# A change to a kernel

A Trainium2 kernel in raw Bass. Each change is traced through the code before it is run; then its result is given, and at the end why.

## The inputs

From the reference program:

~~~python
D_MODEL = 2048
BATCH = 1
SEQ = 256
DEPTH = 1
HEAD_DIM = 128
N_HEADS = D_MODEL // HEAD_DIM
MOBA_HEADS = N_HEADS // 2
NSA_HEADS = N_HEADS - MOBA_HEADS
NSA_KV_GROUPS = 2
NSA_REP = NSA_HEADS // NSA_KV_GROUPS
MOBA_WIDTH = MOBA_HEADS * HEAD_DIM
NSA_WIDTH = NSA_HEADS * HEAD_DIM
NSA_KV_WIDTH = NSA_KV_GROUPS * HEAD_DIM
NSA_N_GATES = 3 * NSA_HEADS
IN_COLS = 4 * MOBA_WIDTH + 2 * NSA_WIDTH + 6 * NSA_KV_WIDTH + NSA_N_GATES
MOBA_BLOCK = 256
MOBA_TOPK = 3
MOBA_Q_CHUNK = 32
CMP_BLOCK = 32
CMP_STRIDE = 16
CMP_HIDDEN = 2 * HEAD_DIM
SEL_BLOCK = 64
SEL_TOPK = 8
WINDOW = 512
NSA_Q_CHUNK = 64
ROPE_THETA = 10000.0
EPS = 1e-6
kernel_name = 'hybrid_moba_nsa_layer'
_drawn_inputs = setup_inputs
def setup_inputs(seed: int = 0) -> dict:
    key = jax.random.key(seed)
    ks = jax.random.split(key, 13)
    f32 = jnp.float32
    def nrm(k, shape, fan_in):
        return jax.random.normal(k, shape, f32) * (fan_in ** -0.5)
    x = jax.random.normal(ks[0], (BATCH, SEQ, D_MODEL), f32)
    positions = jnp.broadcast_to(jnp.arange(SEQ, dtype=jnp.int32)[None, :], (BATCH, SEQ))
    w_in = nrm(ks[1], (DEPTH, D_MODEL, IN_COLS), D_MODEL)
    g_norm = 1.0 + 0.01 * jax.random.normal(ks[2], (DEPTH, D_MODEL), f32)
    pe_ck = 0.1 * jax.random.normal(ks[3], (DEPTH, CMP_BLOCK, HEAD_DIM), f32)
    pe_cv = 0.1 * jax.random.normal(ks[4], (DEPTH, CMP_BLOCK, HEAD_DIM), f32)
    w_ck1 = nrm(ks[5], (DEPTH, CMP_BLOCK * HEAD_DIM, CMP_HIDDEN), CMP_BLOCK * HEAD_DIM)
    w_ck2 = nrm(ks[6], (DEPTH, CMP_HIDDEN, HEAD_DIM), CMP_HIDDEN)
    w_cv1 = nrm(ks[7], (DEPTH, CMP_BLOCK * HEAD_DIM, CMP_HIDDEN), CMP_BLOCK * HEAD_DIM)
    w_cv2 = nrm(ks[8], (DEPTH, CMP_HIDDEN, HEAD_DIM), CMP_HIDDEN)
    g_out_moba = 1.0 + 0.01 * jax.random.normal(ks[9], (DEPTH, MOBA_WIDTH), f32)
    g_out_nsa = 1.0 + 0.01 * jax.random.normal(ks[10], (DEPTH, NSA_WIDTH), f32)
    w_out = nrm(ks[11], (DEPTH, D_MODEL, D_MODEL), D_MODEL)
    g_final = 1.0 + 0.01 * jax.random.normal(ks[12], (D_MODEL,), f32)
    return {'x': x, 'positions': positions, 'w_in': w_in, 'g_norm': g_norm,
            'pe_ck': pe_ck, 'pe_cv': pe_cv, 'w_ck1': w_ck1, 'w_ck2': w_ck2,
            'w_cv1': w_cv1, 'w_cv2': w_cv2, 'g_out_moba': g_out_moba,
            'g_out_nsa': g_out_nsa, 'w_out': w_out, 'g_final': g_final}
def setup_inputs(seed=0):
    import zlib
    import numpy as np
    out = dict(_drawn_inputs(seed))
    spreads = {}
    factors = {'g_norm': 4.292,
     'pe_ck': 7.078,
     'g_out_moba': 64.0,
     'g_out_nsa': 64.0,
     'g_final': 33.851,
     'pe_cv': 7.803}
    for name, (base, spread) in spreads.items():
        noise = np.random.default_rng([zlib.crc32(name.encode()), seed]).standard_normal(out[name].shape)
        drawn = base * np.exp(spread * noise) if base else spread * noise
        out[name] = jnp.asarray(drawn.astype(out[name].dtype))
    for name, factor in factors.items():
        out[name] = (out[name] * factor).astype(out[name].dtype)
    return out
~~~

## The kernel

This version passes the check below. Parts that the changes do not touch are left out, as marked.

~~~python
import concourse.bass as bass
from concourse import mybir
from contextlib import ExitStack
S, D, P, HD = 256, 2048, 128, 128
MT = S // P
KT = D // P
NH = 8
HW = NH * HD
CW = 512
UK = 4
UPC = KT // UK
HPC = CW // HD
NG, NGATE = 2, 24
NCMP, CL, CS, CH = 15, 32, 16, 256
SCALE = HD ** -0.5
EPS = 1e-6
NEG = -3.0e38
# ... lines 18 to 24 left out
CHUNKS = [("kc", COL_KC, 0), ("kv", COL_KS, 0), ("kv", COL_KW, 1), ("nq", COL_NQ, 0), ("nq", COL_NQ + CW, 1),
          ("mq", COL_MQ, 0), ("mk", COL_MK, 0), ("mv", COL_MV, 0), ("mq", COL_MQ + CW, 1),
          ("mk", COL_MK + CW, 1), ("mv", COL_MV + CW, 1),
          ("z", COL_MZ, 0), ("z", COL_MZ + CW, 1), ("z", COL_NZ, 2), ("z", COL_NZ + CW, 3)]
NC = len(CHUNKS)
NPROJ = NC * UPC
# ... lines 31 to 33 left out
PAIRS = [(11, 12), (13, 14), (NC + 2, NC + 3)]
# ... lines 35 to 41 left out
def stream():
# ... lines 43 to 63 left out
    for c, g in OUT_UNITS[:-1]:
        plain(NC + c, g)
    a, b = PAIRS[2]
    ring.append(("early", 2))
    plain(NC + OUT_UNITS[-1][0], OUT_UNITS[-1][1])
# ... lines 69 to 74 left out
UNITS, RING = stream()
NU = len(UNITS)
# ... lines 77 to 96 left out
    return slot - 2 if 60 <= slot < 65 else ROUNDED_AT.get(slot)
OUT_SLOT = [OUT_DONE[0], OUT_DONE[1] + 1, OUT_DONE[2]]
SQUARES_SLOT = [OUT_DONE[0] + 1, None, OUT_DONE[2]]
RAW, SPL = 3, 3
FIRST = 3
HH, LH, HL = 0, 1, 2
ORDER_0 = [(HH, 0, 0), (LH, 0, 0), (HH, 0, 1), (LH, 0, 1), (HL, 0, 0), (HL, 0, 1), (HH, 1, 0), (HL, 1, 0), (HH, 1, 1), (HL, 1, 1),
           (LH, 1, 0), (LH, 1, 1), (HH, 0, 2), (LH, 0, 2), (HH, 1, 2), (HL, 0, 2), (LH, 1, 2), (HL, 1, 2), (HH, 0, 3), (LH, 0, 3),
           (HH, 1, 3), (LH, 1, 3), (HL, 0, 3), (HL, 1, 3)]
ORDER_N = [(HH, m, k) for m in range(MT) for k in range(UK)] + [(LH, m, k) for m in range(MT) for k in range(UK)] + \
# ... lines 107 to 112 stand in the diff
ROPED = ("kv", "mq", "mk")
def act_reads(i):
    return sum(ACT_READS[k] for k in KINDS[:i + 1])
def dve_reads(i):
    return sum(DVE_READS[k] for k in KINDS[:i + 1])
def rope_sums(i):
    return 2 * sum(k in ROPED for k in KINDS[:i + 1])
Q_RAW, Q_MQ, Q_MK = 0, [8, 0], [12, 4]
Q_COS, Q_SIN = 8, 9
TRIG_SLOT = 14
# ... lines 123 to 183 left out
def build_layer(nc, x, positions, inv_freq, w_in, g_norm, pe_ck, pe_cv, w_ck1, w_ck2, w_cv1, w_cv2,
# ... lines 185 to 187 left out
    with ExitStack() as ctx:
        def sb(name, shape, dt=F32):
            return ctx.enter_context(nc.sbuf_tensor(name, shape, dt))
        def sem(name):
            return ctx.enter_context(nc.semaphore(name))
        xo = sb("xo", [P, MT, D])
        xT_hi, xT_lo = sb("xT_hi", [P, KT, S], F32R), sb("xT_lo", [P, KT, S], F32R)
        ymT_hi, ymT_lo = sb("ymT_hi", [P, NH, S], F32R), sb("ymT_lo", [P, NH, S], F32R)
        w_raw = sb("w_raw", [P, RAW, UK, CW])
        w_hi, w_lo = sb("w_hi", [P, SPL, UK, CW], F32R), sb("w_lo", [P, SPL, UK, CW], F32R)
        Q = sb("Q", [P, 16, S])
        k_hi, k_lo = sb("k_hi", [P, NG, 2, S], F32R), sb("k_lo", [P, NG, 2, S], F32R)
        q_hi, q_lo = ymT_hi, ymT_lo
        acc = Q[:, 0:16, :].rearrange("p a b -> p (a b)").rearrange("p (m d) -> p m d", m=MT)
        KV8 = sb("KV8", [P, D + CS])
        g_fin = KV8[:, 0:D]
        kvpe = KV8[:, 0:D].rearrange("p (v h g t) -> p v h g t", v=2, h=2, g=NG)
        mv = KV8[:, 0:D].rearrange("p (m c) -> p m c", m=MT)
        nv = sb("nv", [P, 2, MT, 2 * HD])
        rope_a, rope_b = sb("rope_a", [P, MT, CW]), sb("rope_b", [P, MT, CW])
        raw_e = sb("raw_e", [P, MT, CW])
        junk = raw_e[:, :, :].rearrange("p m c -> p (m c)").bitcast(BF16)
        prob = sb("prob", [P, 2, 4 * P])
        w2 = prob[:, 0, :].rearrange("p (v t d) -> p v t d", v=2, t=2)
        pT = sb("pT", [P, 2, 512])
# ... lines 213 to 215 left out
        ident = sb("ident", [P, P])
        mask = sb("mask", [P, 3 * P])
        cmask = sb("cmask", [P, MT, 3 * CS])
        mxc, sumc = sb("mxc", [P, MT, HPC]), sb("sumc", [P, MT, HPC])
# ... lines 220 to 222 left out
        ccols = sb("ccols", [P, 96])
        invf, pos_i, pos_f = sb("invf", [P, HALF]), sb("pos_i", [P, MT], I32), sb("pos_f", [P, MT])
        rope_c, rope_s = sb("rope_c", [P, MT, HD]), sb("rope_s", [P, MT, HD])
        squares = rope_c[:, :, :].rearrange("p m d -> p (m d)").bitcast(BF16)
        ssx, rstd, nrstd = sb("ssx", [P, MT]), sb("rstd", [P, MT]), sb("nrstd", [P, MT])
        half_c = sb("half_c", [P, MT])
        mx, sums, coef = sb("mx", [P, 2, 2]), sb("sums", [P, 2, 2]), sb("coef", [P, 2, 2])
        nmx = sb("nmx", [P, 2, 2])
        wv = sb("wv", [P, 2 * CW])
        wg = wv[:, 0:CW].rearrange("p (k c) -> p k c", k=KT)
        sel = sb("sel", [P, 32])
        gate = sb("gate", [P, MT, NGATE])
        gates_of = gate[:, :, :].rearrange("p m (h b) -> p m h b", b=3)
        hid_e, hidT = sb("hid_e", [P, 2, TP]), sb("hidT", [P, 2, 2, TP])
        kcT, vpad = sb("kcT", [P, TP]), wv[:, CW:2 * CW].rearrange("p (h d) -> p h d", h=HPC)
        blk_b11 = sb("blk_b11", [P, 2, CW])[:, :, :]
        blk_b12 = nv[:, :, :, :].rearrange("p a m c -> p (a m c)").rearrange("p (k c) -> p k c", k=2)
        blk_b22, blk_b21 = raw_e[:, :, :], wv[:, :].rearrange("p (k c) -> p k c", k=2)
        xs = raw_e[:, :, :].rearrange("p m c -> p (m c)").rearrange("p (m k t) -> p m k t", m=MT, k=UK)
        xs_hi, xs_lo = [q[:, :, 0:P].rearrange("p (m k) t -> p m k t", m=MT) for q in (q_hi, q_lo)]
        mid_c1, mid_c3 = [rope_b[:, 0, :], KV8[:, 0:CW]], [rope_b[:, 1, :], KV8[:, CW:2 * CW]]
# ... lines 244 to 250 stand in the diff
        b_s, b_o, b_t, b_p = bank("b_s"), bank("b_o"), bank("b_t"), bank("b_p")
        half_banks = [[b_s, proj_b[1][0]], [b_o, proj_b[1][1]]]
        cmp_banks = [b_p, b_t]
        x_in = [sem(f"x_in{q}") for q in range(5)]
        first_in = [sem(f"first_in{n}") for n in range(FIRST * UK)]
        raw_in = [sem(f"raw_in{i}") for i in range(RAW)]
        ck_in = [sem(f"ck_in{i}") for i in range(2)]
        grow_in, crow_in, trig_in, wg_in, w2_in = sem("grow_in"), sem("crow_in"), sem("trig_in"), sem("wg_in"), sem("w2_in")
        acc_in, gfin_in, out_in = sem("acc_in"), sem("gfin_in"), sem("out_in")
        ident_ok, consts_ok, pool_step = sem("ident_ok"), sem("consts_ok"), sem("pool_step")
        sel_ok, xlo_even, rstd_ok, rope_sum, y_done = sem("sel_ok"), sem("xlo_even"), sem("rstd_ok"), sem("rope_sum"), sem("y_done")
        rstdy_ok, rstdf_ok = sem("rstdy_ok"), sem("rstdf_ok")
        crow_pad = sem("crow_pad")
        eq_hi, eq_lo, lq_hi, lk_hi = sem("eq_hi"), sem("eq_lo"), sem("lq_hi"), sem("lk_hi")
        nq_parts, nq_rot, nq_hi, nq_lo, kv_hi = sem("nq_parts"), sem("nq_rot"), sem("nq_hi"), sem("nq_lo"), sem("kv_hi")
        x0_hi, x0_lo, x1_hi, x1_lo, xg_early = sem("x0_hi"), sem("x0_lo"), sem("x1_hi"), sem("x1_lo"), sem("xg_early")
        gmul, pad_ok, cmask_ok = sem("gmul"), sem("pad_ok"), sem("cmask_ok")
        cs_done, cs_out, ct_done, cs_read, pc_shift, pc_exp, pc_ready = sem("cs_done"), sem("cs_out"), sem("ct_done"), sem("cs_read"), sem("pc_shift"), sem("pc_exp"), sem("pc_ready")
        pcT_done, pcT_out = sem("pcT_done"), sem("pcT_out")
        crows_T, x_round, unit_used, t_round = sem("crows_T"), sem("x_round"), sem("unit_used"), sem("t_round")
        ck_used, ck_sum, ck2_done = sem("ck_used"), sem("ck_sum"), sem("ck2_done")
        gates_done, gates_sum, last_done = sem("gates_done"), sem("gates_sum"), sem("last_done")
        scores_done, pt_done, pv_done, y_round = sem("scores_done"), sem("pt_done"), sem("pv_done"), sem("y_round")
        hi_ready, xhi_done, sq_done, trig_act = sem("hi_ready"), sem("xhi_done"), sem("sq_done"), sem("trig_act")
        act_read, ck_exp, ck2_out, gate_exp = sem("act_read"), sem("ck_exp"), sem("ck2_out"), sem("gate_exp")
        first_hi, quarters_ok, exp_done, pt_out, y_sq = sem("first_hi"), sem("quarters_ok"), sem("exp_done"), sem("pt_out"), sem("y_sq")
        yhi_done, fin_sq, fin_act = sem("yhi_done"), sem("fin_sq"), sem("fin_act")
        cols_ok, xg_done, lo_ready, dve_read = sem("cols_ok"), sem("xg_done"), sem("lo_ready"), sem("dve_read")
        dve_step, trig_arg, tables_ok = sem("dve_step"), sem("trig_arg"), sem("tables_ok")
        hid_ready, first_lo, gates_ok, xlo_odd = sem("hid_ready"), sem("first_lo"), sem("gates_ok"), sem("xlo_odd")
        s_read, negmax_ok, prob_ready, o_out = sem("s_read"), sem("negmax_ok"), sem("prob_ready"), sem("o_out")
        y_scaled, yg_done, ylo_done, ssf_ok, fin_dve = sem("y_scaled"), sem("yg_done"), sem("ylo_done"), sem("ssf_ok"), sem("fin_dve")
        t_out = sem("t_out")
# ... lines 284 to 290 stand in the diff
            q, m = r // 2, r % 2
            return Q[:, q * UK:(q + 1) * UK, m * P:(m + 1) * P]
        def unit_src(u):
            c, g = UNITS[u]
            if c < NC:
                col = CHUNKS[c][1]
                src = w_in[0, g * UK * P:(g + 1) * UK * P, col:col + CW]
            else:
                src = w_out[0, g * UK * P:(g + 1) * UK * P, (c - NC) * CW:(c - NC + 1) * CW]
            return src.rearrange("(k p) c -> p k c", p=P)
# ... lines 301 to 307 left out
        def late(kind, m):
            tok = slice(m * P, (m + 1) * P)
# ... lines 310 to 319 left out
        def block_split(p, n):
            r = RING_NO[("early", "middle", "late")[min(n // 2, 2)], p] % SPL
            ks = slice(2, 4) if n in (1, 3, 5) else slice(0, 2)
# ... lines 323 to 325 left out
        def mid_bank(p, i):
            return proj_b[PAIRS[p][0] % 2][(1, 0, 1, 1)[i]]
        def mid_copy(p, i):
            if p == 2:
                return (rope_b[:, 0, :], rope_b[:, 1, :], prob[:, 0, :], prob[:, 1, :])[i]
            return (mid_c1[p], rope_a[:, 1, :], rope_a[:, 0, :], mid_c3[p])[i]
        @block.sync
        def _(sp):
            def x_quarter(q):
                sp.dma_start(xo[:, :, q * CW:(q + 1) * CW],
                             x[0, :, q * CW:(q + 1) * CW].rearrange("(m p) c -> p m c", p=P)).then_inc(x_in[q], 16)
# ... lines 337 to 355 left out
            sp.dma_start(xo[:, 0, 0:CW], x[0, 0:P, 0:CW]).then_inc(x_in[0], 16)
            first_unit(0, [0, 1])
            sp.dma_start(xo[:, 1, 0:CW], x[0, P:2 * P, 0:CW]).then_inc(x_in[4], 16)
# ... lines 359 to 372 left out
            def block(p, n):
                c, k0 = PAIRS[p][(1, 0, 0, 1)[n]], (0, 0, 2, 2)[n]
                w, col = (w_in, CHUNKS[c][1]) if c < NC else (w_out, (c - NC) * CW)
                sp.dma_start((blk_b11, blk_b12, blk_b22, blk_b21)[n],
                             w[0, k0 * P:(k0 + 2) * P, col:col + CW].rearrange("(k p) c -> p k c", p=P)).then_inc(blk_in[n], 16)
            for u in range(RAW, NU):
# ... lines 379 to 410 left out
                if u == 56:
                    sp.wait_ge(scores_done, len(JOBS))
                    sp.wait_ge(mid_done, 6)
                    sp.dma_start(acc, x[0].rearrange("(m p) c -> p m c", p=P)).then_inc(acc_in, 16)
                if u == 60:
                    sp.wait_ge(dve_read, dve_reads(NC - 1))
                    sp.dma_start(g_fin, g_final.rearrange("(a d) -> a d", a=1).to_broadcast([P, D])).then_inc(gfin_in, 16)
            for m in range(MT):
                for c, done, n in ((2, fin_dve, 1), (0, fin_act, 1), (1, fin_act, 2), (3, fin_dve, 2)):
                    sp.wait_ge(done, 2 * m + n)
                    cols = slice(c * CW, (c + 1) * CW)
                    sp.dma_start(out[0, m * P:(m + 1) * P, cols], acc[:, m, cols]).then_inc(out_in, 16)
            sp.wait_ge(out_in, 64 * MT)
        @block.gpsimd
        def _(pool):
# ... lines 426 to 443 left out
            nc.gpsimd.memset(KV8[:, D:], 0.0).then_inc(sel_ok, 1)
            for r in (2, 4, 6):
                q = r // 2
                pool.wait_ge(xhi_done, x_steps(r))
                ks = slice(q * UK, (q + 1) * UK)
                nc.gpsimd.tensor_tensor(xT_lo[:, ks, 0:P], x_buf(r), xT_hi[:, ks, 0:P].bitcast(F32), ALU.subtract).then_inc(xlo_even, 1)
            pool.wait_ge(sq_done, 2)
            link(nc.gpsimd.tensor_scalar(ssx[:, :], ssx[:, :], 1.0 / D, EPS, ALU.mult, ALU.add))
            nc.gpsimd.tensor_tensor(rstd[:, :], ssx[:, :], half_c[:, :], ALU.pow).then_inc(rstd_ok, 1)
            pool.wait_ge(rstd_ok, 1)
            nc.gpsimd.tensor_scalar(nrstd[:, :], rstd[:, :], -1.0, None, ALU.mult).then_inc(rstd_ok, 1)
            for i, kind in enumerate(KINDS[:NC]):
                if kind == "nq":
                    n = CHUNKS[i][2]
                    for m in range(MT):
                        pool.wait_ge(nq_parts, 3 * (2 * n + m + 1))
                        nc.gpsimd.tensor_tensor(rope_a[:, m, :], rope_a[:, m, :], rope_b[:, m, :], ALU.add).then_inc(nq_rot, 1)
# ... lines 461 to 468 left out
                if kind in ROPED:
                    w = 2 * HD if kind == "kv" else CW
                    for m in range(MT):
                        pool.wait_ge(dve_read, dve_reads(i - 1) + 2 * (m + 1))
                        nc.gpsimd.tensor_tensor(rope_a[:, m, 0:w], rope_a[:, m, 0:w], rope_b[:, m, 0:w],
                                                ALU.add).then_inc(rope_sum, 1)
                elif kind == "z":
                    n = CHUNKS[i][2]
                    z = (rope_a, rope_b)[n % 2]
                    if n == 0:
                        pool.wait_ge(o_out, 2 * NH)
                    for m in range(MT):
                        pool.wait_ge(z_ok, 2 * n + m + 1)
                        nc.gpsimd.tensor_tensor(xo[:, m, n * CW:(n + 1) * CW], xo[:, m, n * CW:(n + 1) * CW],
                                                z[:, m, :], ALU.mult).then_inc(y_done, 1)
                    if n % 2:
                        h = n // 2
                        pool.wait_ge(y_sq, 4 * (h + 1))
                        link(nc.gpsimd.tensor_tensor(rstdy[:, h, :], ssy[:, h, :, 0], ssy[:, h, :, 1], ALU.add))
                        link(nc.gpsimd.tensor_scalar(rstdy[:, h, :], rstdy[:, h, :], 1.0 / HW, EPS, ALU.mult, ALU.add))
                        nc.gpsimd.tensor_tensor(rstdy[:, h, :], rstdy[:, h, :], half_c[:, :], ALU.pow).then_inc(rstdy_ok, 1)
            pool.wait_ge(gfin_in, 16)
            for c in range(3):
                for m in range(MT):
                    pool.wait_ge(fin_sq, 2 * c + m + 1)
                    nc.gpsimd.tensor_tensor(acc[:, m, c * CW:(c + 1) * CW], acc[:, m, c * CW:(c + 1) * CW],
                                            g_fin[:, c * CW:(c + 1) * CW], ALU.mult).then_inc(gmul, 1)
            for m in range(MT):
                one = slice(m, m + 1)
                pool.wait_ge(ssf_ok, m + 1)
                nc.gpsimd.tensor_tensor(rstdf[:, one], ssf[:, m, 3:4], half_c[:, one], ALU.pow).then_inc(rstdf_ok, 1)
        @block.tensor
        def _(pe):
            def transpose4(bank_, srcs, done):
                for n, src in enumerate(srcs):
                    last = nc.tensor.transpose(bank_[:, n * P:(n + 1) * P], src, ident[:, :])
                last.then_inc(done, 1)
            def x_round_(r):
# ... lines 507 to 516 left out
                else:
                    transpose4((b_t, b_p)[r % 2], srcs, x_round)
            def three_products(dst, a_hi, a_lo, b_hi, b_lo, first, last, goes_on=False):
                nc.tensor.matmul(dst, a_hi, b_hi, start=first, stop=False, skip_group_check=goes_on)
                nc.tensor.matmul(dst, a_hi, b_lo, start=False, stop=False, skip_group_check=goes_on)
                return nc.tensor.matmul(dst, a_lo, b_hi, start=False, stop=last, skip_group_check=goes_on)
            def operands(u, m, k):
                c, g = UNITS[u]
                if c < NC:
                    row, sh, sl = g * UK + k, xT_hi, xT_lo
                else:
                    row, sh, sl = (g * UK + k, ymT_hi, ymT_lo) if g < 2 else ((g - 2) * UK + k, xT_hi, xT_lo)
                tok = slice(m * P, (m + 1) * P)
                wh, wl = split_of(u)
                return proj_b[c % 2][m][:, :], sh[:, row, tok], sl[:, row, tok], wh[:, k, :], wl[:, k, :]
            def bank_free(c):
                if c >= 2:
                    pe.wait_ge(act_read, act_reads(c - 2))
                    pe.wait_ge(dve_read, dve_reads(c - 2))
            def first_product(u, kind, m, k):
                dst, x_hi, x_lo, w_hi_, w_lo_ = operands(u, m, k)
                if kind == HH:
# ... lines 539 to 546 left out
                    return nc.tensor.matmul(dst, x_hi, w_hi_, start=u == 0 and k == 0, stop=False)
                if kind == LH:
# ... lines 549 to 552 left out
                    return nc.tensor.matmul(dst, x_lo, w_hi_, start=False, stop=False)
# ... lines 554 to 557 left out
                return nc.tensor.matmul(dst, x_hi, w_lo_, start=False, stop=u == UPC - 1 and k == UK - 1)
# ... lines 559 to 564 left out
            def unit(u):
# ... lines 566 to 568 left out
                if c >= NC:
# ... lines 570 to 575 left out
                for m in range(MT):
                    for k in range(UK):
                        last = three_products(*operands(u, m, k), g == 0 and k == 0, g == UPC - 1 and k == UK - 1, c in PAIR_OF)
                last.then_inc(unit_used, 1)
            def unit_rows(u, m):
                pe.wait_ge(lo_ready, u - FIRST + 1)
                for k in range(UK):
                    last = three_products(*operands(u, m, k), False, False, True)
                return last
            def seven(p, name):
# ... lines 586 to 592 left out
                wh, wl = block_split(p, n)
                dst = proj_b[PAIRS[p][bank_no // 2] % 2][bank_no % 2][:, :]
                for k in range(2):
                    last = three_products(dst, xh[:, k, :], xl[:, k, :], wh[:, k, :], wl[:, k, :], new and k == 0, k == 1, not new)
# ... lines 597 to 608 left out
                a, b = PAIRS[p]
                pe.wait_ge(mid_out, 4 * p + 3)
                seven(p, "P7").then_inc(mid_done, 1)
                bank_free(b)
                seven(p, "P2")
                pe.wait_ge(mid_out, 4 * p + 4)
                unit_rows(UNIT_NO[a, 1], 1).then_inc(unit_used, 1)
                seven(p, "P4").then_inc(unit_used, 1)
            def last_chunk():
                for m in range(MT):
# ... lines 619 to 626 stand in the diff
                no = ROUND_NO[slot]
                if slot > CMP_SCORE_SLOT[1]:
                    pe.wait_ge(cs_read, 2)
                if slot > CMP_T_SLOT[1]:
                    pe.wait_ge(pcT_out, 2)
                if no:
                    pe.wait_ge(t_out, no)
                else:
                    pe.wait_ge(cols_ok, 2)
                if kind == "kc":
                    pe.wait_ge(act_read, act_reads(i - 1) + which + 1)
                    srcs = [raw_e[:, which, h * HD:(h + 1) * HD] for h in range(HPC)]
                elif kind == "kv":
                    pe.wait_ge(rope_sum, rope_sums(i))
                    srcs = [rope_a[:, m, g * HD:(g + 1) * HD] for g in range(NG) for m in range(MT)]
# ... lines 642 to 647 left out
                else:
                    pe.wait_ge(rope_sum, rope_sums(i - 1) + which[1] + 1)
                    srcs = [rope_a[:, which[1], h * HD:(h + 1) * HD] for h in range(HPC)]
                transpose4(b_t, srcs, t_round)
# ... lines 652 to 702 left out
            def scores(j):
# ... lines 704 to 707 left out
                if kind == "nsa":
                    g, m = h // HPC, b
                    pe.wait_ge(nq_lo, 2 * (g + 1))
                    tok = slice(m * P, (m + 1) * P)
                    keys = [k[:, g, :, 0:(m + 1) * P] for k in (k_hi, k_lo)]
                    dst = b_s[:, 0:width(j)].rearrange("p (b t) -> p b t", b=2)
                    last = three_products(dst, q_hi[:, h, tok], q_lo[:, h, tok], *keys, True, True)
                else:
# ... lines 716 to 719 left out
                    last = three_products(b_s[:, P:3 * P], q_hi[:, h, P:S], q_lo[:, h, P:S], k_hi[:, h % HPC // 2, h % 2, :],
# ... lines 721 to 782 left out
            def y_round_(r):
# ... lines 784 to 793 left out
                transpose4((b_t, b_s, b_p, b_o)[n % 4], [xo[:, m, half * HW + (hg * HPC + h) * HD:half * HW + (hg * HPC + h + 1) * HD]
                                   for h in range(HPC)], y_round)
            def keep_busy(n, tile):
                for _ in range(n):
                    nc.tensor.matmul(proj_b[1][1][:, 0:P], tile, tile, start=True, stop=True)
# ... lines 799 to 850 left out
        def _(act):
# ... lines 852 to 865 left out
            def x1_hi_(half):
                act.wait_ge(x_round, 3 + half)
                act.wait_ge(cols_ok, 1)
                for k in (2 * half, 2 * half + 1):
                    nc.scalar.activation(xT_hi[:, k, P:S], early_src(1, k), ACT.Copy, scale=ccols[:, k:k + 1]).then_inc(x1_hi, 1)
            def early_x_g(r):
                act.wait_ge((x0_lo, x1_lo)[r], UK)
                for k in range(UK):
                    nc.scalar.activation(x_buf(r)[:, k, :], early_src(r, k), ACT.Copy, scale=ccols[:, k:k + 1]).then_inc(xg_early, 1)
            def evac(i):
# ... lines 876 to 881 left out
                for m in range(MT):
                    b = proj_b[i % 2][m]
                    if kind == "kv":
                        act.wait_ge(dve_read, dve_reads(i - 1) + 2 * (m + 1))
                    if kind in ("kc", "nq"):
                        nc.scalar.activation(raw_e[:, m, :], b[:, :], ACT.Copy, scale=rstd[:, m:m + 1]).then_inc(act_read, 1)
                    elif kind == "kv":
                        nc.scalar.activation(nv[:, n, m, :], b[:, 2 * HD:4 * HD], ACT.Copy, scale=rstd[:, m:m + 1]).then_inc(act_read, 1)
                    elif kind == "mv":
                        nc.scalar.activation(mv[:, m, n * CW:(n + 1) * CW], b[:, :], ACT.Copy, scale=rstd[:, m:m + 1]).then_inc(act_read, 1)
# ... lines 892 to 895 left out
            def ys_round():
                act.wait_ge(xs_ok, 2)
                act.wait_ge(unit_used, used(UNIT_NO[NC - 1, 2]))
# ... lines 899 to 909 left out
            def mid_out_(p, i):
# ... lines 911 to 925 left out
                nc.scalar.activation(mid_copy(p, i), mid_bank(p, i)[:, :], ACT.Copy, scale=rstd[:, m:m + 1]).then_inc(mid_out, 1)
            def silu(i):
                n = CHUNKS[i][2]
                for m in range(MT):
                    act.wait_ge(dve_read, dve_reads(i - 1) + m + 1)
                    z = (rope_a, rope_b)[n % 2][:, m, :]
                    nc.scalar.activation(z, z, ACT.Silu).then_inc(z_ok, 1)
            def round_out(slot):
# ... lines 934 to 937 left out
                if kind == "trig":
# ... lines 939 to 942 left out
                    nc.scalar.activation(Q[HALF:HD, Q_SIN, :], sn, ACT.Copy, scale=-1.0).then_inc(t_out, 1)
                    return
                if kind == "kv":
                    nc.scalar.activation(k_hi[:, :, which, :], b_t[:, :].rearrange("p (g t) -> p g t", g=NG), ACT.Copy).then_inc(kv_hi, 1)
                    return
                else:
                    n, m = which
                    first = {"raw": Q_RAW + 4 * n, "mq": Q_MQ[n], "mk": Q_MK[n]}[kind]
                    dst = Q[:, first:first + HPC, m * P:(m + 1) * P]
# ... lines 952 to 957 left out
                nc.scalar.activation(dst, src, ACT.Copy).then_inc(t_out, 1)
            def q_round(slot):
                _, (n, m), _ = ROUNDS[slot]
                act.wait_ge(nq_rot, 2 * n + m + 1)
                nc.scalar.activation(q_hi[:, HPC * n:HPC * (n + 1), m * P:(m + 1) * P], by_head(rope_a, m), ACT.Copy).then_inc(nq_hi, 1)
# ... lines 963 to 966 left out
            def exps(j):
                act.wait_ge(negmax_ok, j + 1)
                b = j % 2
                for n, (c0, c1) in enumerate(parts(j)):
                    last = nc.scalar.activation(prob[:, b, c0:c1], prob[:, b, c0:c1], ACT.Exp, bias=nmx[:, b, n:n + 1],
                                                scale=SCALE, accum_out=sums[:, b, n:n + 1])
# ... lines 973 to 981 left out
            def cmp_exp(n):
                act.wait_ge(pc_shift, n + 1)
                nc.scalar.activation(pc, pc, ACT.Exp, scale=SCALE).then_inc(pc_exp, 1)
# ... lines 985 to 994 left out
            def hidden_exp(kv):
                act.wait_ge(ck_sum, kv + 1)
                nc.scalar.activation(hid_e[:, :, :], b_p[:, 2 * kv * TP:2 * (kv + 1) * TP].rearrange("p (a n) -> p a n", a=2),
                                     ACT.Exp, scale=-1.0).then_inc(ck_exp, 1)
# ... lines 999 to 1008 left out
            def y_squares(n):
                for m in range(MT):
# ... lines 1011 to 1013 left out
                    nc.scalar.activation(squares, xo[:, m, n * CW:(n + 1) * CW], ACT.Square,
                                         accum_out=ssy[:, n // 2, m, n % 2:n % 2 + 1]).then_inc(y_sq, 1)
            def y_hi(r):
                half, hg, m = r
                dst = (ymT_hi, xT_hi)[half]
# ... lines 1019 to 1023 left out
            def final_squares(c, m):
                act.wait_ge(dve_read, dve_reads(NC + c - 1) + m + 1)
                act.wait_ge(*((fin_sq, 2 * c + m) if c + m else (y_sq, 8)))
                nc.scalar.activation(squares, acc[:, m, c * CW:(c + 1) * CW], ACT.Square,
                                     accum_out=ssf[:, m, c:c + 1]).then_inc(fin_sq, 1)
# ... lines 1029 to 1040 left out
            for slot in range(NSLOT):
# ... lines 1042 to 1081 left out
                if slot == 2:
                    for q in range(5):
                        act.wait_ge(x_in[q], 16)
                    for m in range(MT):
                        if m:
                            act.wait_ge(sq_done, m)
                        nc.scalar.activation(junk, xo[:, m, :], ACT.Square, accum_out=ssx[:, m:m + 1]).then_inc(sq_done, 1)
# ... lines 1089 to 1122 left out
                if slot == GATE_SLOT + 1:
                    act.wait_ge(gates_sum, 1)
                    for m in range(MT):
                        nc.scalar.activation(gate[:, m, :], b_o[:, 384 + m * 32:384 + m * 32 + NGATE], ACT.Exp,
                                             scale=nrstd[:, m:m + 1]).then_inc(gate_exp, 1)
# ... lines 1128 to 1135 left out
            for m in range(MT):
                act.wait_ge(rstdf_ok, m + 1)
                for c in range(2):
                    a = acc[:, m, c * CW:(c + 1) * CW]
                    nc.scalar.activation(a, a, ACT.Copy, scale=rstdf[:, m:m + 1]).then_inc(fin_act, 1)
        @block.vector
        def _(dve):
# ... lines 1143 to 1147 left out
            def lo(u):
                dve.wait_ge(hi_ready, u - FIRST + 1)
                wh, wl = split_of(u)
                nc.vector.tensor_tensor(wl, w_raw[:, u % RAW], wh.bitcast(F32), ALU.subtract).then_inc(lo_ready, 1)
# ... lines 1152 to 1156 left out
            def x_g(r):
# ... lines 1158 to 1160 left out
                nc.vector.tensor_tensor(x_buf(r), (b_t, b_p)[m][:, :].rearrange("p (k t) -> p k t", k=UK), g, ALU.mult).then_inc(xg_done, 1)
            def x0_hi_(half):
                dve.wait_ge(x_round, half + 1)
                ks = slice(2 * half, 2 * half + 2)
                nc.vector.tensor_tensor(xT_hi[:, ks, 0:P], half_banks[0][half][:, 0:2 * P].rearrange("p (k t) -> p k t", k=2),
                                        ccols[:, ks].unsqueeze(2).to_broadcast([P, 2, P]), ALU.mult).then_inc(x0_hi, 1)
            def x0_lo_(ks):
                for k in ks:
                    dve.wait_ge(x0_hi, k // 2 + 1)
                    nc.vector.scalar_tensor_tensor(xT_lo[:, k, 0:P], half_banks[0][k // 2][:, k % 2 * P:(k % 2 + 1) * P], ccols[:, k:k + 1],
                                                   xT_hi[:, k, 0:P].bitcast(F32), ALU.mult, ALU.subtract).then_inc(x0_lo, 1)
            def x1_lo_(ks):
                for k in ks:
                    dve.wait_ge(x1_hi, 2 * (k // 2) + 2)
                    nc.vector.scalar_tensor_tensor(xT_lo[:, k, P:S], half_banks[1][k // 2][:, k % 2 * P:(k % 2 + 1) * P], ccols[:, k:k + 1],
                                                   xT_hi[:, k, P:S].bitcast(F32), ALU.mult, ALU.subtract).then_inc(x1_lo, 1)
# ... lines 1177 to 1183 left out
            def angles():
# ... lines 1185 to 1187 left out
                for m in range(MT):
                    link(nc.vector.tensor_scalar(trig[:, 0, m * HALF:(m + 1) * HALF], invf[:, :], pos_f[:, m:m + 1], None, ALU.mult))
                link(nc.vector.tensor_scalar(n, ang, INV_2PI, MAGIC, ALU.mult, ALU.add))
                link(nc.vector.tensor_scalar(n, n, MAGIC, None, ALU.subtract))
                link(nc.vector.scalar_tensor_tensor(r, n, -C1, ang, ALU.mult, ALU.add))
                link(nc.vector.scalar_tensor_tensor(r, n, -C2, r, ALU.mult, ALU.add))
                link(nc.vector.scalar_tensor_tensor(r, n, -C3, r, ALU.mult, ALU.add))
                link(nc.vector.tensor_scalar(r, r, PI, -PI, ALU.min, ALU.max))
                link(nc.vector.scalar_tensor_tensor(c, r, -1.0, r, ALU.mult, ALU.max))
                nc.vector.tensor_scalar(c, c, -1.0, 1.5707963267948966, ALU.mult, ALU.add).then_inc(trig_arg, 2)
            def tables():
                dve.wait_ge(trig_act, 2)
                dve.wait_ge(rstd_ok, 1)
                for m in range(MT):
                    sn, cs = trig[:, m, 0:HALF], trig[:, m, HALF:HD]
                    nc.vector.tensor_scalar(rope_c[:, m, 0:HALF], cs, rstd[:, m:m + 1], None, ALU.mult).then_inc(tables_ok, 1)
                    nc.vector.tensor_scalar(rope_c[:, m, HALF:HD], cs, rstd[:, m:m + 1], None, ALU.mult).then_inc(tables_ok, 1)
                    nc.vector.tensor_scalar(rope_s[:, m, 0:HALF], sn, rstd[:, m:m + 1], -1.0, ALU.mult, ALU.mult).then_inc(tables_ok, 1)
                    nc.vector.tensor_scalar(rope_s[:, m, HALF:HD], sn, rstd[:, m:m + 1], None, ALU.mult).then_inc(tables_ok, 1)
            def rope(i):
# ... lines 1208 to 1215 left out
                for m in range(MT):
                    b = proj_b[i % 2][m][:, 0:nh * HD]
# ... lines 1218 to 1220 left out
                    nc.vector.tensor_tensor(rope_a[:, m, 0:nh * HD].rearrange("p (h d) -> p h d", h=nh), heads, cosb,
                                            ALU.mult).then_inc(dve_read, 1)
                    sinb = rope_s[:, m, :].rearrange("p (a d) -> p a d", a=2).unsqueeze(1).to_broadcast([P, nh, 2, HALF])
                    nc.vector.tensor_tensor(rope_b[:, m, 0:nh * HD].rearrange("p (h a d) -> p h a d", h=nh, a=2),
                                            halves[:, :, ::-1, :], sinb, ALU.mult).then_inc(dve_read, 1)
            def nq_rope(slot):
# ... lines 1227 to 1230 left out
                raw, tok = Q[:, Q_RAW + HPC * n:Q_RAW + HPC * (n + 1), m * P:(m + 1) * P], slice(m * P, (m + 1) * P)
                nc.vector.tensor_tensor(by_head(rope_a, m), raw, Q[:, Q_COS, tok].unsqueeze(1).to_broadcast([P, HPC, P]),
                                        ALU.mult).then_inc(nq_parts, 1)
                for to, of in ((slice(0, HALF), slice(HALF, HD)), (slice(HALF, HD), slice(0, HALF))):
                    nc.vector.tensor_tensor(by_head(rope_b, m)[to], raw[of],
                                            Q[of, Q_SIN, tok].unsqueeze(1).to_broadcast([HALF, HPC, P]), ALU.mult).then_inc(nq_parts, 1)
            def q_residual(slot):
                _, (n, m), _ = ROUNDS[slot]
                dve.wait_ge(nq_hi, 2 * n + m + 1)
                hs, tok = slice(HPC * n, HPC * (n + 1)), slice(m * P, (m + 1) * P)
                nc.vector.tensor_tensor(q_lo[:, hs, tok], by_head(rope_a, m), q_hi[:, hs, tok].bitcast(F32), ALU.subtract).then_inc(nq_lo, 1)
# ... lines 1242 to 1245 left out
            def late_residual(slot):
# ... lines 1247 to 1249 left out
                nc.vector.tensor_tensor(lo_, b_t[:, :].rearrange("p (h t) -> p h t", h=HPC), hi_.bitcast(F32), ALU.subtract).then_inc(t_out, 1)
            def k_residual(slot):
                _, n, _ = ROUNDS[slot]
                dve.wait_ge(kv_hi, n + 1)
                nc.vector.tensor_tensor(k_lo[:, :, n, :], b_t[:, :].rearrange("p (g t) -> p g t", g=NG), k_hi[:, :, n, :].bitcast(F32),
                                        ALU.subtract).then_inc(t_out, 1)
            def kc_out(slot):
                _, m, _ = ROUNDS[slot]
                dve.wait_ge(t_round, ROUND_NO[slot] + 1)
                for kv in range(2):
                    src = b_t[:, kv * 2 * P:(kv + 1) * 2 * P].rearrange("p (a l) -> p a l", l=CS)
                    for half in range(2):
                        pe_ = ccols[:, 32 + kv * CL + half * CS:32 + kv * CL + (half + 1) * CS].unsqueeze(1).unsqueeze(1)
                        dst = kvpe[:, kv, half, :, m * P:(m + 1) * P].rearrange("p g (n l) -> p g n l", l=CS)
                        last = nc.vector.tensor_tensor(dst, src.rearrange("p (g n) l -> p g n l", g=NG),
                                                       pe_.to_broadcast([P, NG, P // CS, CS]), ALU.add)
                last.then_inc(t_out, 1)
            def hidden(kv):
                dve.wait_ge(ck_exp, kv + 1)
                link(nc.vector.tensor_scalar(hid_e[:, :, :], hid_e[:, :, :], 1.0, None, ALU.add))
                link(nc.vector.reciprocal(hid_e[:, :, :], hid_e[:, :, :]))
                nc.vector.tensor_tensor(hidT[:, kv, :, :], b_p[:, 2 * kv * TP:2 * (kv + 1) * TP].rearrange("p (a n) -> p a n", a=2),
                                        hid_e[:, :, :], ALU.mult).then_inc(hid_ready, 1)
            def gates():
                dve.wait_ge(gate_exp, 2)
                link(nc.vector.tensor_scalar(gate[:, :, :], gate[:, :, :], 1.0, None, ALU.add))
                nc.vector.reciprocal(gate[:, :, :], gate[:, :, :]).then_inc(gates_ok, 1)
            def cmp_shift(n):
                dve.wait_ge(ct_done, n + 1)
                dve.wait_ge(cmask_ok, 2)
                link(nc.vector.tensor_tensor(pc, cmp_banks[n][:, S:2 * S].rearrange("p (m h k) -> p m h k", m=MT, h=HPC),
                                             cmask[:, :, CS * (1 - n):CS * (1 - n) + TP].unsqueeze(2).to_broadcast([P, MT, HPC, TP]), ALU.add))
# ... lines 1282 to 1286 left out
            def cmp_norm(n):
                dve.wait_ge(pc_exp, n + 1)
                link(nc.vector.tensor_reduce(sumc[:, :, :], pc, mybir.AxisListType.X, ALU.add))
                link(nc.vector.tensor_scalar(sumc[:, :, :], sumc[:, :, :], 1e-30, None, ALU.max))
                link(nc.vector.reciprocal(sumc[:, :, :], sumc[:, :, :]))
                link(nc.vector.tensor_tensor(sumc[:, :, :], sumc[:, :, :], gates_of[:, :, HPC * n:HPC * (n + 1), 0], ALU.mult))
                nc.vector.tensor_tensor(pc, pc,
                                        sumc[:, :, :].unsqueeze(3).to_broadcast([P, MT, HPC, TP]), ALU.mult).then_inc(pc_ready, 1)
            def row_max(j):
# ... lines 1296 to 1298 left out
                for n, (c0, c1) in enumerate(parts(j)):
                    nc.vector.tensor_tensor_reduce(out=prob[:, j % 2, c0:c1], in0=b_s[:, c0:c1], in1=mask[:, slice(*mask_cols(j, n))],
                                                   scale=1.0, scalar=NEG, op0=ALU.add, op1=ALU.max,
                                                   accum_out=mx[:, j % 2, n:n + 1]).then_inc(s_read, 1)
                dve.wait_ge(s_read, score_reads(j))
                nc.vector.tensor_scalar(nmx[:, j % 2, :], mx[:, j % 2, :], FLOOR, -SCALE,
                                        ALU.max, ALU.mult).then_inc(negmax_ok, 1)
            def normalise(j):
# ... lines 1307 to 1311 left out
                if kind == "nsa":
                    link(nc.vector.tensor_tensor(c, c, gates_of[:, b, h, 1:3], ALU.mult))
                for i, (c0, c1) in enumerate(parts(j)):
                    last = nc.vector.tensor_scalar(prob[:, j % 2, c0:c1], prob[:, j % 2, c0:c1], coef[:, j % 2, i:i + 1], None, ALU.mult)
# ... lines 1316 to 1321 left out
            def scaled(i):
                n = CHUNKS[i][2]
                z = (rope_a, rope_b)[n % 2]
# ... lines 1325 to 1330 left out
                for m in range(MT):
                    nc.vector.scalar_tensor_tensor(z[:, m, :], proj_b[i % 2][m][:, :], rstd[:, m:m + 1], copies[m],
                                                   ALU.mult, ALU.add).then_inc(dve_read, 1)
            def mid_add(i):
                m, c = ((0, 3), (1, 2), (0, 2), (1, 3))[i]
                dve.wait_ge(mid_out, 4 * 2 + i + 1)
                a = acc[:, m, c * CW:(c + 1) * CW]
                nc.vector.tensor_tensor(a, mid_copy(2, i), a, ALU.add).then_inc(mid_added, 1)
            def y_sums():
# ... lines 1340 to 1344 left out
                step(nc.vector.tensor_tensor(ys, ymT_hi[:, 0:UK, :].bitcast(F32), ymT_lo[:, 0:UK, :].bitcast(F32), ALU.add), 5)
                step(nc.vector.tensor_tensor(d, c, d, ALU.add), 6)
# ... lines 1347 to 1352 left out
            def x_sums():
# ... lines 1354 to 1358 left out
                step(nc.vector.tensor_tensor(xs.rearrange("p m k t -> p k m t"), *[t[:, 0:UK, :].bitcast(F32).rearrange(
                    "p k (m t) -> p k m t", m=MT) for t in (xT_hi, xT_lo)], ALU.add), 1)
                step(nc.vector.tensor_tensor(d, c, d, ALU.add), 2)
# ... lines 1362 to 1382 left out
            def y_scale(half):
                dve.wait_ge(rstdy_ok, half + 1)
                for m in range(MT):
                    y = xo[:, m, half * HW:(half + 1) * HW]
                    nc.vector.tensor_scalar(y, y, rstdy[:, half, m:m + 1], None, ALU.mult).then_inc(y_scaled, 1)
# ... lines 1388 to 1392 left out
            def y_times_g(r):
                half, hg, m = r
                n = Y_NO[r]
                bank_ = (b_t, b_s, b_p, b_o)[n % 4]
# ... lines 1397 to 1402 left out
                nc.vector.tensor_tensor(yg, bank_[:, :].rearrange("p (h t) -> p h t", h=HPC),
                                        ccols[:, g0:g0 + HPC].unsqueeze(2).to_broadcast([P, HPC, P]), ALU.mult).then_inc(yg_done, 1)
            def y_residual(r):
# ... lines 1406 to 1410 left out
                sl = (slice(None), slice(hg * HPC, (hg + 1) * HPC), slice(m * P, (m + 1) * P))
                nc.vector.tensor_tensor(lo_[sl], yg, hi_[sl].bitcast(F32), ALU.subtract).then_inc(ylo_done, 1)
            def residual(c, m):
                if c == 3:
                    dve.wait_ge(last_done, m + 1)
                else:
                    dve.wait_ge(unit_used, used(unit_at(OUT_DONE[c])))
                if c == 0:
                    dve.wait_ge(acc_in, 16)
                a = acc[:, m, c * CW:(c + 1) * CW]
# ... lines 1421 to 1435 stand in the diff
                nc.vector.scalar_tensor_tensor(a, a, r, g_fin[:, 3 * CW:4 * CW], ALU.mult, ALU.mult).then_inc(fin_dve, 1)
            dve.wait_ge(crows_T, 1)
            nc.vector.tensor_copy(ccols[:, 0:KT], b_p[:, 0:KT]).then_inc(cols_ok, 1)
            dve.wait_ge(cols_ok, 1)
            x0_hi_(0)
            x0_lo_([0, 1])
            first_lo_(0, [0, 1])
            x0_hi_(1)
            x1_lo_([0, 1])
            x0_lo_([2, 3])
# ... lines 1446 to 1453 left out
            for slot in range(NSLOT):
# ... lines 1455 to 1485 left out
                if slot == LATE_BLOCKS[2]:
                    for m in range(MT):
                        residual(1, m)
                    block_lo(2, 4)
                    block_lo(2, 5)
                if slot > 1 and rounded_at(slot) is not None and rounded_at(slot) < NU:
# ... lines 1492 to 1544 left out
                    gates()
                if slot in CMP_TOKEN_SLOT:
                    cmp_shift(CMP_TOKEN_SLOT.index(slot))
                if slot in (54, 61):
                    y_scale((54, 61).index(slot))
                y_parts(Y_ROUNDS.get(slot, []))
                if slot in (OUT_SLOT[0], OUT_SLOT[2]):
                    for m in range(MT):
                        residual(OUT_SLOT.index(slot), m)
            row_sum(0)
# ... lines 1555 to 1561 stand in the diff
def kernel(**inputs):
    import numpy as _np
    import concourse.bacc as _bacc
    from concourse import mybir as _mybir
    from concourse.bass_utils import run_bass_kernel_spmd as _run
    freq = 1.0 / (_np.float32(10000.0) ** (_np.arange(0, HD, 2, dtype=_np.float32) / _np.float32(HD)))
    inv_freq = _np.ascontiguousarray(_np.broadcast_to(freq.astype(_np.float32), (P, HALF)))
    nc = _bacc.Bacc("TRN2", target_bir_lowering=False, num_devices=1)
    arrays, args = {}, []
    for name in _INS:
# ... lines 1572 to 1574 left out
    args.append(nc.dram_tensor("out_dram", (1, S, D), _mybir.dt.float32, kind="ExternalOutput").ap())
# ... lines 1576 to 1578 left out
~~~

## The check

Each version is built for the chip and then run in the instruction-level simulator with its race detector on. The run must end, and the outputs must be finite and agree with the reference within bounds. A version can fail by a data race, a semaphore race, a deadlock, NaN or inf, wrong values, a read of memory that it has not written, or a refusal by the build. The simulator fills memory that was never written with NaN and refuses most reads of bytes that still belong to an earlier tile. The race detector takes semaphore waits and drains, with what follows from them, as order. Queue order serves between TensorE's matmuls and transposes, except in the row-tile case below; on another engine it does not order a compute instruction's write after an earlier compute instruction's read, whatever the distance. It also counts as data races, when nothing orders them, two engines on one PSUM bank and 32-partition quadrant, reads included; two matmuls from different row tiles of one tiling mode into one bank and quadrant; and two Pool instructions in which different Q7 cores both read or both write the same 16 partitions, the cores being counted from each operand's start partition. A wait on an engine's compute instruction covers its earlier compute instructions. Most reads of SBUF or PSUM bytes last written under another tensor's name are refused, padding included.

## Change 1, to the kernel above

~~~diff
--- before.py
+++ after.py
@@ -107,6 +107,7 @@
           [(HL, m, k) for k in range(UK) for m in range(MT)]
 X_ROUNDS_AT = {(0, 3): [1], (0, 15): [2, 3], (1, 8): [4, 5], (2, 8): [6, 7]}
 LAST = OUT_DONE[2] + 2
+HALVES = slice(0, CW // 2), slice(CW // 2, CW)
 ACT_READS = {"kc": 2, "kv": 2, "nq": 2, "mq": 0, "mk": 0, "mv": 2, "z": 0, "out": 0}
 DVE_READS = {"kc": 0, "kv": 4, "nq": 0, "mq": 4, "mk": 4, "mv": 0, "z": 2, "out": 2}
 KINDS = [c[0] for c in CHUNKS] + ["out"] * 4
@@ -244,7 +245,7 @@
         ys = raw_e[:, :, :].rearrange("p m c -> p (m c)").rearrange("p (k t) -> p k t", k=UK)
         ys_hi, ys_lo = xT_hi[:, NH:NH + UK, :], xT_lo[:, NH:NH + UK, :]
         ssy, rstdy = sb("ssy", [P, 2, MT, 2]), sb("rstdy", [P, 2, MT])
-        ssf, ssf1, rstdf = sb("ssf", [P, MT, 4]), sb("ssf1", [P, MT]), sb("rstdf", [P, MT])
+        ssf, ssf1, rstdf = sb("ssf", [P, MT, 5]), sb("ssf1", [P, MT]), sb("rstdf", [P, MT])
         def bank(name):
             return ctx.enter_context(nc.psum_tensor(name, [P, 512], F32))
         proj_b = [[bank(f"proj{i}{m}") for m in range(MT)] for i in range(2)]
@@ -284,7 +285,7 @@
         blk_in = [sem(f"blk_in{i}") for i in range(4)]
         xs_step, xs_ok, xs_hi_ok, xs_lo_ok = sem("xs_step"), sem("xs_ok"), sem("xs_hi_ok"), sem("xs_lo_ok")
         blk_hi, blk_lo, blk_sum = sem("blk_hi"), sem("blk_lo"), sem("blk_sum")
-        mid_added = sem("mid_added")
+        mid_added, half_added, half_squares = sem("mid_added"), sem("half_added"), sem("half_squares")
         mid_done, mid_out, z_ok = sem("mid_done"), sem("mid_out"), sem("z_ok")
         block = ctx.enter_context(nc.Block())
         def x_buf(r):
@@ -619,8 +620,16 @@
                     for u in (NU - 2, NU - 1):
                         if m == 0:
                             pe.wait_ge(lo_ready, u - FIRST + 1)
+                        if m and u == NU - 1:
+                            break
                         for k in range(UK):
                             last = three_products(*operands(u, m, k), False, u == NU - 1 and k == UK - 1, True)
+                    if m == 0:
+                        last.then_inc(last_done, 1)
+                for cols in HALVES:
+                    for k in range(UK):
+                        dst, x_hi_, x_lo_, wh, wl = operands(NU - 1, 1, k)
+                        last = three_products(dst[:, cols], x_hi_, x_lo_, wh[:, cols], wl[:, cols], False, k == UK - 1, True)
                     last.then_inc(last_done, 1)
             def round_(slot):
                 kind, which, i = ROUNDS[slot]
@@ -1421,15 +1430,30 @@
                 if c >= 2:
                     dve.wait_ge(mid_added, 4)
                 nc.vector.tensor_tensor(a, proj_b[(NC + c) % 2][m][:, :], a, ALU.add).then_inc(dve_read, 1)
+            def last_half(h):
+                dve.wait_ge(last_done, 2 + h)
+                a = acc[:, 1, 3 * CW:4 * CW][:, HALVES[h]]
+                nc.vector.tensor_tensor(a, proj_b[(NC + 3) % 2][1][:, HALVES[h]], a, ALU.add).then_inc(half_added, 1)
+                dve.wait_ge(half_added, h + 1)
+                done = nc.vector.tensor_tensor_reduce(out=rope_a[:, 1, HALVES[h]], in0=a, in1=a, scale=1.0 / D,
+                                                      scalar=ssf[:, 1, 4:5] if h else ssf1[:, 1:2],
+                                                      op0=ALU.mult, op1=ALU.add, accum_out=ssf[:, 1, 3:4] if h else ssf[:, 1, 4:5])
+                done.then_inc(*((ssf_ok, 1) if h else (half_squares, 1)))
             def row_sum(m):
                 dve.wait_ge(fin_sq, 5 + m)
                 link(nc.vector.tensor_reduce(ssf1[:, m:m + 1], ssf[:, m, 0:3], mybir.AxisListType.X, ALU.add))
                 link(nc.vector.tensor_scalar(ssf1[:, m:m + 1], ssf1[:, m:m + 1], 1.0 / D, EPS, ALU.mult, ALU.add))
             def final(m):
                 a = acc[:, m, 3 * CW:4 * CW]
-                dve.wait_ge(dve_read, dve_reads(NC + 2) + m + 1)
-                nc.vector.tensor_tensor_reduce(out=rope_a[:, m, :], in0=a, in1=a, scale=1.0 / D, scalar=ssf1[:, m:m + 1],
-                                               op0=ALU.mult, op1=ALU.add, accum_out=ssf[:, m, 3:4]).then_inc(ssf_ok, 1)
+                if m == 0:
+                    residual(3, 0)
+                    dve.wait_ge(dve_read, dve_reads(NC + 2) + 1)
+                    nc.vector.tensor_tensor_reduce(out=rope_a[:, m, :], in0=a, in1=a, scale=1.0 / D, scalar=ssf1[:, m:m + 1],
+                                                   op0=ALU.mult, op1=ALU.add, accum_out=ssf[:, m, 3:4]).then_inc(ssf_ok, 1)
+                else:
+                    last_half(0)
+                    dve.wait_ge(half_squares, 1)
+                    last_half(1)
                 dve.wait_ge(rstdf_ok, m + 1)
                 r = rstdf[:, m:m + 1]
                 nc.vector.tensor_scalar(acc[:, m, 2 * CW:3 * CW], acc[:, m, 2 * CW:3 * CW], r, None, ALU.mult).then_inc(fin_dve, 1)
@@ -1555,7 +1579,6 @@
             row_sum(1)
             dve.wait_ge(gmul, 6)
             for m in range(MT):
-                residual(3, m)
                 final(m)
 _INS = ["x", "positions", "inv_freq", "w_in", "g_norm", "pe_ck", "pe_cv", "w_ck1", "w_ck2", "w_cv1", "w_cv2",
         "g_out_moba", "g_out_nsa", "w_out", "g_final"]
~~~

### Trace

1. The diff, hunk by hunk.
- Line 107: adds `HALVES`, columns 0:256 and 256:512 of a 512-column chunk.
- Line 244: `ssf` grows from `[P, MT, 4]` to `[P, MT, 5]`, 8 more bytes per partition.
- Line 284: adds semaphores `half_added` and `half_squares`.
- Line 619, PE `last_chunk`: row block 1 of unit NU-1 is now run in two column halves; `last_done` is raised three times instead of two.
- Line 1421, DVE: adds `last_half(h)`, which reads half of `proj_b[(NC + 3) % 2][1]`, adds into `acc`, and squares into `ssf` columns 4 and 3. `final(m)` now calls `residual(3, 0)` or the two halves.
- Line 1555: removes `residual(3, m)` from the tail loop.

2. PE loop by hand. For m=0: u=NU-2 runs k=0..3, u=NU-1 runs k=0..3 with `stop` at k=3, then `if m == 0: last.then_inc(last_done, 1)`, so the value becomes 1. For m=1: u=NU-2 runs k=0..3, and u=NU-1 meets `if m and u == NU - 1: break`. Then `for cols in HALVES` runs k=0..3 with three matmuls each, 12 per half. After half 0 `last_done` is 2; after half 1 it is 3. Every product of row block 1 is still issued exactly once: each column of unit NU-1 gets 12 products. The weight wait `lo_ready` for NU-1 was made at m=0 on the same engine, so the operands of the halves are ready.

3. Accumulation flags. Is either half a new group that clears the bank? `three_products(..., False, k == K-1, True)` passes `first=False`, so no `first_mm` appears and no has_written bits are cleared in the bank. Half 1 therefore still adds onto the earlier partial sum. The `stop` on half 0 has no hardware effect by the Trainium skill's PSUM page, and `skip_group_check` is True. Values are right as far as this goes.

4. Operand shapes. `dst[:, cols]` is `[P, 256]`, `wh[:, cols]` is `[P, 256]` of F32R, `x_hi_` is `[P, 128]`. An output of 256 fp32 lies within one 2 KiB bank. These are legal.

5. Which bank do the halves write? NC is 15, counted from `CHUNKS` (kc, two kv, two nq, two mq, two mk, two mv, four z). `operands` gives `proj_b[c % 2][m]`, with m=1. The DVE side reads `proj_b[(NC + 3) % 2][1]`, which is `proj_b[18 % 2][1] = proj_b[0][1]`. The definition of `OUT_UNITS` is left out, but the previous tail read `proj_b[(NC + c) % 2][m]` with c=3 after `last_done` reached m+1, so the last units' result is in that bank. `bank(name)` allocates `[P, 512]` F32, 2048 bytes, one whole bank per tensor. Both halves are thus in one bank, over all four quadrants.

6. DVE `last_half(0)`: `dve.wait_ge(last_done, 2 + h)` with h=0 waits for 2. That value is reached when the k=3 matmul of the first column half completes. Then `nc.vector.tensor_tensor(a, proj_b[(NC + 3) % 2][1][:, HALVES[h]], a, ALU.add)` reads columns 0:256 of `proj_b[0][1]`.
What does PE do at that point? After the matmul carrying the second `last_done`, it issues 12 more matmuls into `dst[:, 256:512]` of the same bank. Does any wait stand between them? In the printed `for cols in HALVES` body there is no `pe.wait_ge`; PE does not wait for `half_added`. On the DVE side nothing waits for `last_done` 3 before the read of half 0; that wait comes only in `last_half(1)`. So the read of columns 0:256 and the writes to columns 256:512 have no order in either direction.

7. Do disjoint columns excuse it? The Trainium skill's PSUM page states that a collision is by bank and 32-partition quadrant, not by address, and that a TensorE write with a VectorE read at disjoint columns of one bank raised `PSUM_COLLISION` on every run. The check likewise counts two engines on one bank and quadrant as a data race, reads included. Both accesses span partitions 0:128, so all four quadrants coincide. This is a fault on the printed lines, and timing favours overlap too: DVE is released exactly as PE begins half 1.

8. Row block 0: `residual(3, 0)` waits `last_done` 1 and reads `proj_b[0][0]` while PE writes `proj_b[0][1]`. The banks are different, so no collision arises there.

9. `last_half` on the SBUF side. `half_added` goes to 1 and is awaited as 1 before `a` is squared, then 2 for h=1. The first reduce takes `scalar=ssf1[:, 1:2]`, written by `row_sum(1)` through `link`, and puts its result in `ssf[:, 1, 4:5]` with `half_squares` 1. `final` waits that before `last_half(1)`, which reads it as its seed and writes `ssf[:, 1, 3:4]`. `row_sum` reads only columns 0:3, so the new column 4 never enters it unwritten. `ssf_ok` gets 1 from m=0 and 1 from h=1, matching the Pool's `ssf_ok, m + 1` and its read of `ssf[:, m, 3:4]`.

10. The removed call. `last_half` no longer raises `dve_read` for m=1 of c=3. Printed waits reach at most `dve_reads(NC + 2) + 1`, in `final(0)`, and `final_squares` with c up to 2; `residual(3, 0)` supplies that one. The `mid_added` 4 wait is made in `residual(3, 0)`, ahead of the halves on the same engine. `fin_dve` still gets two per m, agreeing with SP's `2 * m + n`. No wait is stranded.

11. Weighing. Arithmetic and semaphore counts agree, and space growth is trivial. The one fault is the DVE read of `proj_b[0][1]` columns 0:256 unordered against PE writes to columns 256:512 of the same bank. It holds on every schedule, since no wait orders the pair. The forecast is a data race by PSUM bank conflict.

Verdict before the run: it fails with a data race (chance of passing: 3 in 100).

### Result

The version failed with a data race.

~~~text
PsumBankConflict: PSUM bank conflict (core 0): DVE READ(proj01) and the earlier PE WRITE(proj01) both use PSUM bank 1, partitions 0-31, and nothing orders them: the earlier instruction is PE instruction #2311 and engine DVE is only synchronized with PE instructions through #2299.
Prior Instruction I-3187 :  PE Matmult out=[dt.float32@proj01_set+256:[[512, 128], [1, 256]]] in=[dt.float32r@w_hi_set+1792:[[6144, 128], [1, 256]], dt.float32r@xT_lo_set+1920:[[4096, 128], [1, 128]]] start_tensor_calc=False stop_tensor_calc=True tile_size=(128, 128) tile_position=(0, 0)  update:S[last_done]++1
Current Instruction I-4823 : DVE TensorTensor wait:S[last_done]>=2 out=[dt.float32@Q_set+3584:[[4096, 128], [1, 256]]] in=[dt.float32@proj01_set:[[512, 128], [1, 256]], dt.float32@Q_set+3584:[[4096, 128], [1, 256]]] op=AluOpType.add  update:S[half_added]++1
~~~

## Trying a fix

Step 6 already found this. The message's DVE read of proj01 is the half 0 add after `last_done` 2 (PE #2299); PE #2311, twelve instructions later, ends half 1 at column 256 of that bank. A separate bank for half 1 keeps the overlap, whereas a PE wait would stall.

~~~diff
--- before.py
+++ after.py
@@ -624,11 +624,15 @@
                             break
                         for k in range(UK):
-                            last = three_products(*operands(u, m, k), False, u == NU - 1 and k == UK - 1, True)
+                            last = three_products(*operands(u, m, k), False, (m == 1 or u == NU - 1) and k == UK - 1, True)
                     if m == 0:
                         last.then_inc(last_done, 1)
-                for cols in HALVES:
+                for h, cols in enumerate(HALVES):
+                    if h:
+                        pe.wait_ge(dve_read, dve_reads(NC + 2))
                     for k in range(UK):
                         dst, x_hi_, x_lo_, wh, wl = operands(NU - 1, 1, k)
-                        last = three_products(dst[:, cols], x_hi_, x_lo_, wh[:, cols], wl[:, cols], False, k == UK - 1, True)
+                        if h:
+                            dst = proj_b[(NC + 2) % 2][0][:, :]
+                        last = three_products(dst[:, cols], x_hi_, x_lo_, wh[:, cols], wl[:, cols], h == 1 and k == 0, k == UK - 1, True)
                     last.then_inc(last_done, 1)
             def round_(slot):
@@ -1434,5 +1438,9 @@
                 dve.wait_ge(last_done, 2 + h)
                 a = acc[:, 1, 3 * CW:4 * CW][:, HALVES[h]]
-                nc.vector.tensor_tensor(a, proj_b[(NC + 3) % 2][1][:, HALVES[h]], a, ALU.add).then_inc(half_added, 1)
+                if h:
+                    nc.vector.tensor_tensor(a, proj_b[(NC + 2) % 2][0][:, HALVES[1]], a, ALU.add).then_inc(half_added, 1)
+                else:
+                    both = acc[:, 1, 3 * CW:4 * CW]
+                    nc.vector.tensor_tensor(both, proj_b[(NC + 3) % 2][1][:, :], both, ALU.add).then_inc(half_added, 1)
                 dve.wait_ge(half_added, h + 1)
                 done = nc.vector.tensor_tensor_reduce(out=rope_a[:, 1, HALVES[h]], in0=a, in1=a, scale=1.0 / D,
~~~

Half 1 starts its own group in `proj_b[1][0]`, after `residual(2, 0)` and `residual(2, 1)` have been counted, so the DVE may drain `proj_b[0][1]` meanwhile. Its first add takes all 512 columns, including half 1's earlier partial sum; the second adds the remaining products. Both adds stay ordered by `half_added`. The risks are a left-out later use of the borrowed bank and the stop marks, now also set where the full-width products end. Both look small. Chance of passing: 88 in 100.

The patched version passed the check.

The pass bears out the cause and the bank chosen; the patched version was not run on a chip. The patch cures the fault: the DVE add and half 1 use different banks. Still overlapped are half 0's add and squares, but that first add is 512 columns wide instead of 256, and half 1 also waits for `dve_reads(NC + 2)`. The extra stop mark was not tested alone, so its need is unproven.

## Why change 1 failed

PSUM order is owed by bank and 32-partition quadrant, whatever the columns: the check states it, and so does the Trainium skill's PSUM page. Before the change, `residual(3, m)` read a row's bank only after that row's last matmul, and the other row had its own bank. The fault is real on a chip too: that page reports `PSUM_COLLISION` and mostly wrong read data for overlapping accesses, disjoint columns included.

The trace in hindsight. The forecast of the trace was right. Steps 6 and 7 decided it: the early release of the DVE read, and the rule by bank and quadrant. The message bears out the bank of step 5 and the count of 12 in step 6. The failing result does not test the arithmetic of steps 3 and 9; the patched version passes with the `half_added`, `half_squares` and `ssf` chain of step 9 and the `dve_read` count of step 10 kept. Step 5 inferred the last units' bank from the previous tail's read; the printed index fixes the DVE side and the message names the PE side.

To carry over. When a matmul's output is split by columns so that another engine can start on the first part early, check that each matmul still to come either writes a different PSUM bank or quadrant, or is ordered after that engine's access; disjoint columns do not take the place of either.
